# A change to a kernel

A Trainium2 kernel in raw Bass. Each change is traced through the code before it is run; then its result is given, and at the end why.

## The inputs

From the reference program:

~~~python
D_MODEL = 1024
BATCH = 1
SEQ = 256
DEPTH = 2
HEAD_DIM = 64
N_SB_HEADS = 12
SB_WIDTH = N_SB_HEADS * HEAD_DIM
N_MEM_HEADS = 4
MEM_WIDTH = N_MEM_HEADS * HEAD_DIM
MEM_TOKENS = 256
MIX_WIDTH = SB_WIDTH + MEM_WIDTH
POOL_WINDOWS = (2, 4, 8, 16)
N_POOL_GROUPS = len(POOL_WINDOWS)
POOL_WIDTH = SB_WIDTH
POOL_GROUP = POOL_WIDTH // N_POOL_GROUPS
D_FF = -(-8 * D_MODEL // (3 * 256)) * 256
SB_BLOCK = 128
N_A_LAYERS = DEPTH // 2
N_B_LAYERS = DEPTH - N_A_LAYERS
EPS = 1e-6
DEPTH_2 = 1
N_HEADS_A = 8
N_IDX_HEADS = 8
IDX_DIM = 32
TOPK_TOKENS = 256
N_HEADS_B = 8
N_KV_GROUPS_B = 2
HEADS_PER_GROUP = N_HEADS_B // N_KV_GROUPS_B
CMP_BLOCK = 32
CMP_STRIDE = 16
CMP_HIDDEN = 128
SLC_BLOCK = 64
N_SLC_BLOCKS = 16
WINDOW = 512
FORCED_SCORE = 1.0e4
N_BUCKETS = 32
MAX_DISTANCE = 128
D_FF_2 = 4 * D_MODEL
Q_BLOCK_A = 128
Q_BLOCK_B = 64
W_QA = N_HEADS_A * HEAD_DIM
W_KA = HEAD_DIM
W_VA = HEAD_DIM
W_QI = N_IDX_HEADS * IDX_DIM
W_KI = IDX_DIM
W_WI = N_IDX_HEADS
def setup_inputs(seed=0):
    out = dict(first_inputs(seed))
    for name, value in second_inputs(seed + 1).items():
        if name != "x":
            out[name + "_2"] = value
    return out
def setup_inputs(seed=0):
    import zlib
    import numpy as np
    out = dict(_drawn_inputs(seed))
    spreads = {}
    factors = {'mem_norm': 8.0,
     'kv_norm': 2.841,
     'b_norm_mix': 4.897,
     'norm_mix_2': 3.283,
     'cmp_pe_k_2': 8.0,
     'cmp_pe_v_2': 3.078,
     'norm_mlp_2': 3.141,
     'norm_final_2': 2.727}
    for name, (base, spread) in spreads.items():
        noise = np.random.default_rng([zlib.crc32(name.encode()), seed]).standard_normal(out[name].shape)
        drawn = base * np.exp(spread * noise) if base else spread * noise
        out[name] = __import__('jax').numpy.asarray(drawn.astype(out[name].dtype))
    for name, factor in factors.items():
        out[name] = (out[name] * factor).astype(out[name].dtype)
    return out
~~~

## The kernel

This version passes the check below. Parts that the changes do not touch are left out, as marked.

~~~python
import math
from contextlib import ExitStack
import numpy as np
import concourse.bass as bass
from concourse import mybir
S = 256
D = 1024
P = 128
KC = D // P
FF1 = 2816
FF2 = 4096
SB = 768
HD = 64
# ... lines 14 to 17 left out
NEG = -1.0e30
TAKEN = -3.0e38
TABLE_J0 = 255
PAD = 16
# ... lines 22 to 32 left out
U0, G0, EMPTIED_BY, PAIR = {}, {}, [], []
# ... lines 34 to 38 left out
    for _k in range(_g):
# ... lines 40 to 42 left out
for _n, _c, _g, _e in JOBS:
    for _k in range(_g):
        if _n in QUADS:
            PAIRS[G0[_n] + _k] = ((0, 1), (2, 3))[_k % 2]
        if _n in ("a_down", "b_down"):
            PAIR[G0[_n] + _k] = 2 + _k
            PAIRS[G0[_n] + _k] = (2 + _k,)
def emptied(g, engine):
    return EMPTIED_BY[:g + 1].count(engine)
GAMMAS = ["mem_norm", "a_norm_mix", "a_norm_ffn", "kv_norm", "b_norm_mix", "b_norm_ffn", "norm_mix_2",
          "norm_mlp_2", "final_norm"]
GCOL = {n: 8 * i for i, n in enumerate(GAMMAS)}
NGROW = 8 * len(GAMMAS) + SB // P
NORMS = ["a_mix", "mem", "a_ffn", "b_mix", "b_ffn", "final1", "mix2", "mlp2", "final2"]
NORM = {n: i for i, n in enumerate(NORMS)}
SET = {n: i for i, n in enumerate(["a_mix", "mem", "a_ffn", "b_mix", "b_ffn", "mix2", "branches", "mlp2"])}
HALF = {n: i for i, n in enumerate(["in", "a_out", "a_down", "q", "b_out", "b_down", "branch_a", "out2", "down2"])}
A0 = {"mem_a": 0, "mem_b": 4, "nsa": 8, "dsa": 24}
O0 = {"mem_a": 0, "sb": 2, "mem_b": 8, "nsa": 10, "dsa": 14}
def build(nc, A):
# ... lines 63 to 65 left out
    with ctx:
        def sem(name):
            return ctx.enter_context(nc.semaphore(name))
        first = (nc.sbuf_base + 511) // 512 * 512
        plan = {"at": 0}
        def place(name, cols, dt=fp32, at=None):
            if at is None:
                at = plan["at"]
                plan["at"] += cols
            return nc.alloc_sbuf_tensor_at(name, [P, cols], dt, offset=first + 4 * at)
# ... lines 76 to 81 left out
        m_hi = place("m_hi", KC * S, f32r)
        m_lo = place("m_lo", KC * S, f32r)
# ... lines 84 to 92 left out
        kvm = place("kvm", 2 * 2 * 512)
# ... lines 94 to 107 left out
        assert first + 4 * plan["at"] <= nc.sbuf_usable_end, (first + 4 * plan["at"], nc.sbuf_usable_end)
        cur = {"at": r1}
        def over(name, cols):
            t = place(name, cols, at=cur["at"])
            cur["at"] += cols
            assert cur["at"] <= r2, name
# ... lines 114 to 141 left out
        cur["at"] = r1
        strip = over("strip", 16 * 384)
        front = over("front", 2 * W_FRONT)
# ... lines 145 to 151 stand in the diff
        s_gact, s_gdve = sem("groups_emptied_act"), sem("groups_emptied_dve")
        s_x, s_mem, s_cst, s_pin, s_out = (sem(n) for n in ("x_loaded", "mem_loaded", "consts_loaded",
                                                                  "pool_loaded", "out_stored"))
# ... lines 155 to 162 left out
        s_blank, s_gw, s_rT0, s_rb0 = (sem(n) for n in ("window_blanks", "group_weights_split", "mixer_rms_turned",
                                                        "mixer_rms_rows"))
        s_ghi, s_glo = sem("grouped_hi"), sem("grouped_lo")
# ... lines 166 to 172 stand in the diff
        s_rTq, s_rbq = sem("query_rms_turned"), sem("query_rms_rows")
        s_sg, s_hb, s_ht, s_hhi, s_hlo = (sem(n) for n in ("gate_act", "hidden", "hidden_transposed",
                                                         "hidden_hi", "hidden_lo"))
# ... lines 176 to 202 left out
        def ch(t, c, n=1):
            return t[:, c * S:(c + n) * S]
        def chT(t, c, T):
            return t[:, c * S + T * P:c * S + (T + 1) * P]
        def bank(b, lo=0, hi=512):
            return ps[:, b, lo:hi]
        def both(t, cols, lo, n=512):
            return t[:, 0:2 * cols].rearrange("p (t n) -> p t n", t=2)[:, :, lo:lo + n]
        def pair_banks(q, lo=0, hi=512):
            return ps[:, 2 * q:2 * q + 2, lo:hi]
        def quad_banks(k, lo=0, hi=512):
            return ps[:, 4 * k:4 * k + 4, lo:hi]
        def slot(t, k, lo=0, hi=1024):
# ... lines 216 to 225 left out
        rst = {n: tiny[:, 160 + 2 * i:162 + 2 * i] for i, n in enumerate(NORMS + ["front"])}
        rms_rows = kvm[:, 0:S]
# ... lines 228 to 243 left out
        per = cw[0:32, 578:706]
        stack = cw[0:60, 706:736]
        acc = pb[0:60, 0:512]
        def x2(n, z=None):
            v = m_hi[:, 966 * n:966 * n + 960].rearrange("p (j z c) -> p j z c", j=16, z=2)
# ... lines 249 to 254 left out
        dup = kvm[:, 0:2 * 768]
        def prob_of(p, e, lo, hi):
            return prob[:, 768 * (p % 2) + 384 * e + lo:768 * (p % 2) + 384 * e + hi]
# ... lines 258 to 261 left out
        def mem_probs(stage, h, lo=0, hi=512):
            return memP[stage][:, 512 * h + lo:512 * h + hi]
        def mem_probsT(h, lo=0, hi=512):
# ... lines 265 to 272 stand in the diff
        def _(sp):
            def x_half(nb):
# ... lines 275 to 321 left out
            for j in range(2):
                load(U0["front_a"] + j, 0, A["front"][j * P:(j + 1) * P, :])
# ... lines 324 to 333 left out
        def _(pool):
# ... lines 335 to 347 left out
            for g, w in enumerate(WINDOWS):
                for t in range(w - 1):
                    blank(early[:, PAD * g + t:PAD * g + t + 1], float(w) / (t + 1))
            assert blanks[0] == N_BLANK
            pool.wait_ge(s_pin, 16)
            for n, (rows, part, at) in enumerate(GROUP_PARTS):
# ... lines 354 to 363 left out
            nc.gpsimd.memset(stage[0:16, 0:512], NEG).then_inc(s_tab, 1)
            pool.wait_ge(s_tab, 1)
            pool.wait_ge(s_tin, 16)
            for n, (lo, hi) in enumerate(BUCKETS):
# ... lines 368 to 379 left out
            for n, kv in enumerate(("k", "v")):
                pool.dma_start(per[16 * n:16 * n + 16, :], A[f"cmp_pe_{kv}_2"].rearrange("(j r) d -> j (r d)", r=2))\
                    .then_inc(s_ind, 16)
                pool.dma_start(w2[:, HD * n:HD * n + HD], A[f"cmp_w2_{kv}_2"]).then_inc(s_ind, 16)
# ... lines 384 to 388 left out
            pool.wait_ge(s_gact, emptied(G0["front"] + 1, "act"))
            copied(X_KC, C_KC + HD, -HD, HD)
            copied(X_VC, C_VC + HD, -HD, HD)
            pool.wait_ge(s_gact, emptied(G0["front"] + 2, "act"))
            copied(X_KA, C_KA, 0, HD)
            copied(X_KI, C_KI, 0, 32)
            copied(X_KS, C_KS + HD, -HD, HD)
            pool.wait_ge(s_gact, emptied(G0["front_rest"], "act"))
            copied(X_KW, C_KW + HD, -HD, HD)
            pool.wait_ge(s_sel, 1)
            for h in range(8):
                if h == 6:
                    pool.wait_ge(s_m, A0["nsa"] + 16)
                for T, (lo, hi) in enumerate(CAUSAL):
# ... lines 403 to 410 left out
        def _(act):
# ... lines 412 to 418 left out
            def split_hi(us, i=0, n=UNIT):
# ... lines 420 to 422 left out
                A_(ring(w_hi, us)[:, 0:n], ring(raw, us)[:, 0:n], ACT.Copy).then_inc(s_hi, 1)
# ... lines 424 to 432 left out
            def transposed_hi(k, dsts, banks):
                for r in banks:
                    act.wait_ge(s_tp, 4 * k + r + 1)
                    for j in range(2):
                        for g, hi in dsts:
                            c = 2 * r + j
                            src = bank(4 + r, S * j, S * j + S)
                            if g is None:
                                ins = A_(ch(hi, c), src, ACT.Copy)
                            else:
                                ins = A_(ch(hi, c), src, ACT.Copy, scale=gam[:, g + c:g + c + 1])
                    ins.then_inc(s_nhi, 1)
            def enter_norm(norm, prev, set_, dsts, following, rows_first=False, squares_first=False):
# ... lines 446 to 451 left out
                act.wait_ge(s_gdve, emptied(G0[prev], "dve"))
# ... lines 453 to 456 left out
                act.wait_ge(s_gdve, emptied(G0[prev] + 1, "dve"))
# ... lines 458 to 466 left out
            def mem_copy(stage, p):
                act.wait_ge(s_pt, A0[stage] + 2 * p + 1)
                A_(mem_probsT(2 * p), bank(MEM_L[p]), ACT.Copy).then_inc(s_ptc, 1)
            def mem_hi(stage, p):
                pair_hi((O0[stage] + p, 6 + p), s_pv, A0[stage] + 2 * p + 2, a_hi if stage == "mem_a" else m_hi)
# ... lines 472 to 478 stand in the diff
            def presplit(name):
                for j in range(2):
# ... lines 481 to 484 left out
            def empty_group(g, view, norm, func=ACT.Copy, hi=512):
# ... lines 486 to 488 left out
                ins.then_inc(s_gact, 1)
            k_x, k_m = SET["a_mix"], SET["mem"]
            to_a, to_m = [(GCOL["a_norm_mix"], a_hi)], [(GCOL["mem_norm"], m_hi)]
            def part_hi(n, us=0):
# ... lines 493 to 497 left out
                A_(w_hi[:, v], raw[:, v], ACT.Copy).then_inc(s_hi if n == 3 else s_inh, 1)
# ... lines 499 to 516 left out
            A_(root_rows[:, :], bank(4, 0, S), ACT.Copy).then_inc(s_rb0, 1)
            split_hi(U0["mem_a"])
            act.wait_ge(s_idn, 2)
            A_(ident_r[:, :], ident[:, :], ACT.Copy).then_inc(s_idr, 1)
# ... lines 521 to 528 left out
            empty_group(G0["mem_a"], both(kvm[:, 0:1024], 512, 0), "mem")
            def grouped_hi(c):
                act.wait_ge(s_grp, c + 1)
                g = 8 * len(GAMMAS) + c
                A_(ch(a_hi, c), bank(c % 2, 0, S), ACT.Copy, scale=gam[:, g:g + 1]).then_inc(s_ghi, 1)
            def q_copy(k, dst, b, scale):
                act.wait_ge(s_qk, k)
                A_(dst, bank(b), ACT.Copy, scale=scale).then_inc(s_qkc, 1)
            q_copy(1, mkTA[:, :], 5, 1.0)
            split_hi(U0["a_out"])
            for n in range(2):
                act.wait_ge(s_pool, 4 * n + 4)
                A_(pool_hi[:, 3 * S * n:3 * S * n + 3 * S].rearrange("p (c n) -> p c n", n=S),
                   windows(win_u)[:, 3 * n:3 * n + 3, PAD:], ACT.Copy).then_inc(s_poolh, 1)
# ... lines 543 to 556 left out
            empty_group(G0["mem_b"], both(kvm[:, 1024:2048], 512, 0), "mem")
# ... lines 558 to 560 left out
            def rms_rows_copy(n):
                act.wait_ge(s_rT, n)
                A_(rms_rows, bank(4, 0, S), ACT.Copy).then_inc(s_rb, 1)
            def corrections(job, counted, bs, b_of):
                if not isinstance(b_of, int) or b_of >= 2:
                    act.wait_ge(s_gdve, emptied(G0[job] - 1, "dve") + b_of - 1)
                A_(slices(slot(mlp_b, bs % 2)), quad_banks(bs % 2, S, 2 * S), ACT.Copy).then_inc(s_cor, 1)
            def gated_act(name, done, norm):
                def body(bs, i, entry=False):
# ... lines 570 to 581 left out
                    A_(h_hi[:, bass.ds(512 * bs + 1024 * i, 512)], slot(mlp_a, bs % 2, 512, 1024), ACT.Copy).then_inc(s_hhi, 1)
# ... lines 583 to 620 left out
            A_(rms_rows, bank(4, 0, S), ACT.Copy).then_inc(s_rbq, 1)
# ... lines 622 to 624 left out
            A_(sb_neg_r[:, :].rearrange("p (z n) -> p z n", z=2), sb_neg, ACT.Copy).then_inc(s_neg, 1)
# ... lines 626 to 644 left out
            def sb_weights(p):
# ... lines 646 to 648 left out
                A_(sbW[:, 768 * (p % 2):768 * (p % 2) + 768].rearrange("p (z n) -> p z n", z=2),
                   ps[:, SB_BANK[p % 3]:SB_BANK[p % 3] + 2, 0:384], ACT.Exp).then_inc(s_wt, 1)
            def sb_hi(p):
                pair_hi((O0["sb"] + p, p), s_sbpv, p + 1)
# ... lines 653 to 691 left out
            def cmp_copy(n):
                act.wait_ge(s_mm, U0[("cmp_k", "cmp_v")[n]] + 1)
                A_(acc[:, 256 * n:256 * n + 256], ps[0:60, 7, 256 * n:256 * n + 256], ACT.Copy).then_inc(s_acc, 1)
            def x2_hi(n):
                act.wait_ge(s_x2p, n + 1)
                A_(x2(n, 0), x2_tokens(n), ACT.Copy).then_inc(s_x2h, 1)
# ... lines 698 to 703 left out
            A_(peT, bank(4, 0, 32), ACT.Copy).then_inc(s_pec, 1)
# ... lines 705 to 709 left out
            q_copy(6, ch(TT, 8, 2), 4, 1.0)
            q_copy(7, ch(TT, 10, 2), 5, 1.0)
            cmp_copy(0)
            split_hi(U0["front_a"])
# ... lines 714 to 719 left out
            split_hi(U0["front_a"] + 1)
            act.wait_ge(s_gact, emptied(G0["front_rest"], "act"))
# ... lines 722 to 730 left out
            q_copy(8, ch(TT, 4, 2), 6, HD ** -0.5)
            q_copy(9, ch(TT, 6, 2), 5, HD ** -0.5)
            act.wait_ge(s_cmpp, 1)
            A_(kcmpT, bank(7, 0, 30), ACT.Copy)
            A_(vcmp, bank(7, 128, 256), ACT.Copy).then_inc(s_cmpc, 1)
            split_hi(U0["gates"] + 1)
            q_copy(10, ch(TT, 12, 2), 4, 1.0)
            front_block("front_a", 0, U0["front_a"] + 2, 0)
            q_copy(11, ch(TT, 14, 2), 7, 1.0)
            act.wait_ge(s_clm, 1)
            A_(pc_v, pc_v, ACT.Exp).then_inc(s_cex, 1)
            split_hi(U0["gates"] + 2)
            def gate_block(b):
                act.wait_ge(s_mm, U0["gates"] + 2 * b + 2)
# ... lines 745 to 750 stand in the diff
                        act.wait_ge(s_pt, a0 + 2 * p - 3 + e)
                        A_(probT_of(p - 2, e), bank(TB + e, 0, 384), ACT.Copy).then_inc(s_ptc, 1)
                if p < n:
                    for e in range(2):
                        a = a0 + 2 * p + e
                        act.wait_ge(s_m, a + 1)
                        for T, (lo, hi) in enumerate(CAUSAL):
                            v = prob_of(p, e, lo, hi)
# ... lines 759 to 761 left out
                if p == 0:
                    q_copy(12, ch(TT, 0, 2), 6, HD ** -0.5)
                if p == 1:
                    q_copy(13, ch(TT, 2, 2), 7, HD ** -0.5)
                    act.wait_ge(s_cpt, 1)
# ... lines 767 to 774 stand in the diff
            for n in (1, 0):
                v = both(gates, 2 * D, D * n, D)
# ... lines 777 to 784 left out
            def up2(bs, i, qs=(0, 1)):
# ... lines 786 to 791 left out
                A_(h_hi[:, bass.ds(1024 * bs + 2048 * i, 1024)], slot(mlp_a, bs % 2), ACT.Copy).then_inc(s_hhi, 1)
# ... lines 793 to 801 left out
            def last_squares(T):
                for n, (lo, hi) in enumerate(LAST_COLUMNS[T]):
                    act.wait_ge(s_xadd, 2 * T + n + 1)
                    A_(tok(kvm, D, T)[:, lo:hi], tok(x_sb, D, T)[:, lo:hi], ACT.Square, scale=D ** -0.5,
# ... lines 806 to 809 left out
            def last_rows(T):
# ... lines 811 to 813 left out
                A_(v, v, ACT.Copy, scale=rst["final2"][:, T:T + 1]).then_inc(s_fin2, 1)
# ... lines 815 to 819 left out
        def _(dve):
# ... lines 821 to 836 left out
            def inverse_rms(name, tile=None):
                at = slice(0, 2) if tile is None else slice(tile, tile + 1)
# ... lines 839 to 851 left out
            def transposed_lo(k, dsts, banks):
                for r in banks:
                    dve.wait_ge(s_nhi, 4 * k + r + 1)
                    for j in range(2):
                        for g, hi, lo in dsts:
                            c = 2 * r + j
                            src, h = bank(4 + r, S * j, S * j + S), ch(hi, c).bitcast(fp32)
                            if g is None:
                                ins = V.tensor_tensor(ch(lo, c), src, h, ALU.subtract)
                            else:
                                ins = V.scalar_tensor_tensor(ch(lo, c), src, gam[:, g + c:g + c + 1], h,
# ... lines 863 to 880 left out
            def enter_norm(norm, prev, units, set_, dsts, following, sum_first=False):
# ... lines 882 to 895 left out
                if following in ("a_gu", "b_gu"):
                    inverse_rms(norm).then_inc(s_rst, 1)
# ... lines 898 to 907 stand in the diff
                ins.then_inc(s_dve, 1)
                return chain[0]
            def mem_max(stage, h):
                dve.wait_ge(s_lg, A0[stage] + h + 1)
# ... lines 912 to 923 left out
            def mem_lo(stage, p):
                pair_lo((O0[stage] + p, 6 + p), *((a_hi, a_lo) if stage == "mem_a" else (m_hi, m_lo)))
# ... lines 926 to 935 left out
            to_a, to_m = [(GCOL["a_norm_mix"], a_hi, a_lo)], [(GCOL["mem_norm"], m_hi, m_lo)]
# ... lines 937 to 967 left out
            V.scalar_tensor_tensor(qTA[:, :].rearrange("p (z n) -> p z n", z=2),
                                   bank(right + 1).rearrange("p (z n) -> p z n", z=2), HD ** -0.5, rows_over(2),
                                   ALU.mult, ALU.mult).then_inc(s_gdve, 1)
            split_lo(U0["mem_a"] + 1)
            dve.wait_ge(s_gdve, emptied(G0["in"] + 1, "dve"))
# ... lines 973 to 982 left out
            ends = early[:, :].rearrange("p (g n) -> p g n", n=PAD)
            for sums, rows, c0, g in ((SA, slice(0, P), 0, 0), (SA, slice(0, 64), 1, 0),
                                      (SB_, slice(64, P), 1, 1), (SB_, slice(0, P), 2, 1)):
                v = sums[rows, c0:c0 + 4:3, PAD:2 * PAD]
                marked(V.tensor_tensor(v, v, ends[rows, g:g + 3:2], ALU.mult))
# ... lines 988 to 1001 left out
            def grouped_lo(c):
                dve.wait_ge(s_ghi, c + 1)
                g = 8 * len(GAMMAS) + c
                V.scalar_tensor_tensor(ch(a_lo, c), bank(c % 2, 0, S), gam[:, g:g + 1], ch(a_hi, c).bitcast(fp32),
# ... lines 1006 to 1028 left out
            def gated_dve(name, done, norm):
                def body(bs, i, entry=False):
# ... lines 1031 to 1041 left out
                    dve.wait_ge(s_gdve, emptied(G0[name] - 1, "dve") + b_of + 1)
# ... lines 1043 to 1155 left out
            def x2_assemble(n):
                dve.wait_ge(s_x2t, n + 1)
                for par in range(2):
                    for g in range(2):
                        z = S * (g ^ par)
                        src = ps[64 * par:64 * par + 64, 5 + n, z + par:z + par + 1]
# ... lines 1162 to 1178 left out
            dve.wait_ge(s_gact, emptied(G0["front"] + 2, "act"))
            V.tensor_scalar(wi.rearrange("p (t n) -> p t n", t=2), both(front, W_FRONT, C_WI, 8), (8 * 32) ** -0.5, None,
                            ALU.mult).then_inc(s_wi, 1)
            split_lo(U0["front_a"])
            def index_sum(h):
                dve.wait_ge(s_rl, h + 1)
                dve.wait_ge(*((s_ac, h) if h else (s_wi, 1)))
                for T, (lo, hi) in enumerate(CAUSAL):
# ... lines 1187 to 1198 left out
            split_lo(U0["front_a"] + 1)
            dve.wait_ge(s_gbe, 1)
            link(V.tensor_scalar(gb, gb, -NEG, 1.0, ALU.min, ALU.add))
# ... lines 1202 to 1216 left out
            n, a0 = len(CAUSAL_PAIRS), A0["nsa"]
            replaced = 0
            def top_found():
                if replaced:
                    dve.wait_ge(s_dve, replaced)
                for T, (lo, hi) in enumerate(CAUSAL):
                    ins = V.max(top8[:, 8 * T:8 * T + 8], sc[:, lo:hi])
                return marked(ins)
            def top_taken(found):
                dve.wait_ge(s_dve, found)
                for T, (lo, hi) in enumerate(CAUSAL):
# ... lines 1228 to 1231 left out
            for T, (lo, hi) in enumerate(CAUSAL):
# ... lines 1233 to 1237 left out
            for T in range(2):
                for odd in range(2):
                    v = pc[:, 256 * T:256 * T + 256].rearrange("p (h z n) -> p h z n", h=4, z=2)[:, :, odd, 0:15]
                    at = (8 + odd) * 384 + 224 + 128 * T
                    b_ = strip[:, at:at + 1]
                    b_ = bass.AP(b_.tensor, b_.offset, [b_.ap[0], [768, 4], [-16, 15]])
                    src = bank(5 + odd, 60 * T, 60 * T + 60).rearrange("p (h n) -> p h n", h=4)
                    ins = V.tensor_tensor(v, src, b_, ALU.add)
# ... lines 1246 to 1253 left out
            for _k in range(TOPS_AHEAD):
# ... lines 1255 to 1258 left out
            link(V.reciprocal(crec, csum))
            dve.wait_ge(s_gb, 1)
            link(V.tensor_tensor(crec.rearrange("p (t n) -> p t n", t=2), crec.rearrange("p (t n) -> p t n", t=2),
# ... lines 1262 to 1267 stand in the diff
                        a = a0 + 2 * p + e
                        if p >= 2:
# ... lines 1270 to 1280 stand in the diff
                    found = top_found()
                    if k + 1 < TOP_STEPS[p]:
# ... lines 1283 to 1287 left out
                if p < n:
                    inverted = []
                    for e in range(2):
                        dve.wait_ge(s_e, a0 + 2 * p + e + 1)
                        inverted.append(marked(V.reciprocal(rrec[e], rsum[e])))
                    for e in range(2):
                        dve.wait_ge(s_dve, inverted[e])
                        for T, (lo, hi) in enumerate(CAUSAL):
                            v, r = prob_of(p, e, lo, hi), rrec[e][:, T:T + 1]
                            if u["gate"] is None:
                                ins = V.tensor_scalar(v, v, r, None, ALU.mult)
                            else:
# ... lines 1300 to 1307 stand in the diff
                    dve.wait_ge(s_dve, replaced)
                    V.tensor_scalar(sel[:, 0:384], sc[:, 0:384], TAKEN, NEG, ALU.not_equal, ALU.mult).then_inc(s_sel, 1)
# ... lines 1310 to 1319 left out
            for nb in range(2):
# ... lines 1321 to 1324 left out
                dve.wait_ge(s_gdve, emptied(G0["branch_a"] + nb, "dve"))
# ... lines 1326 to 1333 left out
            def up2(bs, i, qs=(0, 1)):
# ... lines 1335 to 1342 left out
                dve.wait_ge(s_gdve, emptied(G0["up2"] - 1, "dve") + b_of + 1)
# ... lines 1344 to 1403 left out
        def _(pe):
            MM = nc.tensor.matmul
# ... lines 1406 to 1408 left out
            def pair_free(g, q):
                before = [h for h in range(g) if q in PAIRS[h]]
                if before:
                    e = EMPTIED_BY[before[-1]]
                    pe.wait_ge(s_gact if e == "act" else s_gdve, emptied(before[-1], e))
# ... lines 1414 to 1528 left out
            def x_flips(prev, nb):
                def call():
                    pe.wait_ge(s_gdve, emptied(G0[prev] + nb, "dve"))
# ... lines 1532 to 1551 left out
            def in_slices(us, c, nb, parts, which, start=False, stop=False):
                for s in range(4):
                    b = 2 * PAIR[G0["in"] + nb] + s // 2
                    at = D * (c % 2) + 512 * nb + P * s
                    ins = MM(bank(b, S * (s % 2), S * (s % 2) + S), ring(parts, us)[:, at:at + P], ch(which, c),
# ... lines 1557 to 1610 left out
            def grouped(c):
# ... lines 1612 to 1619 left out
                for pn, (x, w) in enumerate(((pool_hi, g_hi), (pool_hi, g_lo), (pool_lo, g_hi))):
                    for i, (n, at) in enumerate(blocks):
                        k, col = 3 * (c // 3) + n, 7 * P * (c // 3) + at
                        ins = MM(bank(c % 2, 0, S), w[:, col:col + P], x[:, S * k:S * k + S],
# ... lines 1624 to 1630 left out
            def mem_keys(l):
                return lambda c, T: kvm[:, 1024 * l + 512 * T + P * c:1024 * l + 512 * T + P * c + P]
            def mem_logits(stage, p, qT, mkT):
                for T in range(2):
                    for e in range(2):
                        r = slice(64 * e, 64 * e + 64)
                        ins = MM(bank(MEM_L[p] + e, S * T, S * T + S), qT[r, S * p + P * T:S * p + P * T + P],
                                 mkT[r, S * p:S * p + S], start=True, stop=True)
                        if T:
                            ins.then_inc(s_lg, 1)
# ... lines 1641 to 1653 left out
            def mem_values(stage, l, p):
                o = O0[stage] + p
                if o >= 2:
                    pe.wait_ge(s_olo, o - 1)
                pe.wait_ge(s_ptc, A0[stage] // 2 + p + 1)
                pe.wait_ge(s_ptd, A0[stage] // 2 + p + 1)
# ... lines 1660 to 1666 stand in the diff
            memory_piece(0)
            pe.wait_ge(s_gact, emptied(G0["mem_a"], "act"))
            two_chunks(5, mem_keys(0))
# ... lines 1670 to 1690 left out
            def mixed_a(c):
                if c >= 6:
                    pe.wait_ge(s_olo, c - 5)
            wide_job("a_out", 4, AH, need=mixed_a, inside=x_flips("a_out", 0))
            both_parts = a_both[:, :].rearrange("p (z c n) -> p z c n", z=2, n=S)
            def wide_slices(us, c, k, which):
                for s in which:
                    at = 512 * (c % 4) + P * s
                    ins = MM(bank(4 * k + s).rearrange("p (z n) -> p z n", z=2), ring(w_hi, us)[:, at:at + P], both_parts[:, :, c, :],
                             start=c == 0, stop=False)
                return ins
            def narrow_slices(us, c, k, which):
                for s in which:
                    at = 512 * (c % 4) + P * s
                    ins = MM(bank(4 * k + s, 0, S), ring(w_lo, us)[:, at:at + P], ch(a_hi, c), start=False, stop=c == KC - 1)
# ... lines 1706 to 1715 left out
            def first_block(name, set_, prev, turned=None):
                need, us, g = normed(set_), U0[name], G0[name]
                left = PAIR[G0[prev]]
                halves = [(2 * q, 2 * q + 1) for q in (left, 1 - left)]
                pair_free(g, left)
# ... lines 1721 to 1730 left out
                pair_free(g, 1 - left)
# ... lines 1732 to 1745 left out
            def blocks_loop(name, bs, i):
# ... lines 1747 to 1749 left out
                else:
                    pe.wait_ge(s_gdve, emptied(G0[name] - 1, "dve") + b_of - 1)
# ... lines 1752 to 1774 left out
            def b_round(r):
                pe.wait_ge(s_gact, emptied(G0["kv"] + 1, "act"))
# ... lines 1777 to 1827 left out
            def sb_values(p):
                o = O0["sb"] + p
                pe.wait_ge(s_wt, p + 1)
                pe.wait_ge(s_olo, o - 1)
                outs = [ps[64 * e:64 * e + 64, OB + o % 2, 0:S] for e in range(2)]
                for e in range(2):
                    v0 = SB + HD * (2 * p + e)
                    MM(outs[e], tok(kvB, 2 * SB, 0)[:, v0:v0 + HD], sb_half(sbW, p, e, 0, 256), start=True, stop=False)
                for e in range(2):
                    v0 = SB + HD * (2 * p + e)
# ... lines 1838 to 1869 left out
            pe.wait_ge(s_gdve, emptied(G0["q"], "dve"))
# ... lines 1871 to 1876 left out
            def out_piece(c):
# ... lines 1878 to 1882 left out
                pe.wait_ge(s_olo, O0["sb"] + c + 1)
                out_columns(c // 2, 0, (c % 2,))
            for p in range(5):
                sb_sums(p)
                if p == 1:
                    pe.wait_ge(s_gdve, emptied(G0["q"] + 1, "dve"))
# ... lines 1889 to 1909 left out
            pe.wait_ge(s_olo, O0["mem_b"])
# ... lines 1911 to 1914 left out
            pe.wait_ge(s_olo, O0["nsa"])
# ... lines 1916 to 1926 left out
            def cmp_flips():
                pe.wait_ge(s_gact, emptied(G0["front"] + 1, "act"))
# ... lines 1929 to 1955 left out
            def index_products(four):
                if four:
                    pe.wait_ge(s_rl, 4)
                    pe.wait_ge(s_gact, emptied(G0["front_rest"], "act"))
                else:
                    pe.wait_ge(s_gact, emptied(G0["front"] + 2, "act"))
                for T, (lo, hi) in enumerate(CAUSAL):
                    for q in range(4):
                        r = slice(32 * q, 32 * q + 32)
                        c0 = S * (8 + four) + P * T
                        ins = MM(bank(INDEX_BANK[4 * four + q], lo, hi), TT[r, c0:c0 + P], TT[r, 11 * S:11 * S + hi - lo],
# ... lines 1967 to 1975 left out
            def index_inputs():
                pe.wait_ge(s_gact, emptied(G0["front"] + 2, "act"))
# ... lines 1978 to 1983 left out
            def cmp_kv():
                pe.wait_ge(s_gel, 1)
                for q in range(4):
                    MM(ps[32 * q:32 * q + 32, 7, 0:30], w2[:, 32 * (q % 2):32 * (q % 2) + 32], gel[:, 0:30],
                       start=True, stop=True)
                for g in range(2):
                    for q in range(4):
                        ins = MM(ps[32 * q:32 * q + 32, 7, P + HD * g:P + HD * g + HD], cw[:, 30 + 15 * g:62 + 15 * g],
                                 w2[:, HD:2 * HD], start=True, stop=True)
                ins.then_inc(s_cmpp, 1)
            def q_head(slot0, h, T):
                return TT[64 * (h % 2):64 * (h % 2) + 64, S * (slot0 + h // 2) + P * T:S * (slot0 + h // 2) + P * T + P]
            def cmp_logits():
                pe.wait_ge(s_cmpc, 1)
                pe.wait_ge(s_qkc, 9)
                for T in range(2):
                    for h in range(8):
                        c0 = 60 * T + 15 * (h // 2)
                        r = slice(64 * (h % 2), 64 * (h % 2) + 64)
                        ins = MM(bank(5 + h % 2, c0, c0 + 15), q_head(4, h, T),
# ... lines 2004 to 2013 left out
            def front_a_piece(n):
                us, g = U0["front_a"] + n // 4, G0["front_a"]
# ... lines 2016 to 2022 left out
            def gate_piece(n):
                u, k = n // 4, n % 4
                us, g = U0["gates"] + u, G0["gates"] + u // 2
                if n % 8 == 0:
                    group_free(g)
                if k == 0:
                    pe.wait_ge(s_lo, us + 1)
                ins = mult_pieces(us, [(4 * (u % 2) + k, 2 * PAIR[g], 512, 512 * k)], AH, 0, KC - 1)
                if k == 3:
                    ins.then_inc(s_mm, 1)
            for b in range(3):
                group_free(G0["front"] + b)
                for q in range(2):
                    block_unit(U0["front"] + 2 * b + q, 0, q, G0["front"] + b, AH,
                               before={(0, 0): {2: x_flips("b_down", 1)}, (2, 0): {2: cmp_flips, 3: cmp_flips_exchanged}}.get((b, q)),
# ... lines 2038 to 2063 left out
            front_a_piece(7)
            keys(7, C_KW, X_KW, 6)
            pe.wait_ge(s_idr, 1)
# ... lines 2067 to 2081 stand in the diff
                    pe.wait_ge(s_p, a0 + 2 * p + e + 1)
                    for c in range(3):
                        ins = nc.tensor.transpose(bank(TB + e, P * c, P * c + P), prob_of(p, e, P * c, P * c + P),
                                                  ident[:, :])
                    ins.then_inc(s_pt, 1)
            def pair_values(p):
# ... lines 2088 to 2096 stand in the diff
                        q0 = 32 * (h % 4)
                        MM(outs[e], vcmp[q0:q0 + 15, HD * (h // 4):HD * (h // 4) + HD],
                           pct[q0:q0 + 15, S * (h // 4):S * (h // 4) + S], start=True, stop=False)
                for e in range(2):
                    MM(outs[e], v[0], probT_of(p, e)[:, 0:S], start=u["first"] and not u["cmp"], stop=False)
                for e in range(2):
                    MM(outs[e][:, P:S], v[1], probT_of(p, e)[:, S:S + P], start=False, stop=u["last"])\
                        .then_inc(s_pv, 1)
# ... lines 2105 to 2138 stand in the diff
            pe.wait_ge(s_olo, O0["dsa"] + 4)
            def mix_flips(nb):
                def call():
# ... lines 2142 to 2167 left out
    of = np.where(n < 16, n, np.minimum(large, 31))
# ... lines 2169 to 2174 left out
MEM_OUT = {0: 6, 1: 4, 8: 6, 9: 4}
CAUSAL = ((0, 128), (128, 384))
# ... lines 2177 to 2179 left out
def units_of(o0, chunk0, heads):
    out = []
    for h, branches in enumerate(heads):
        for n, b in enumerate(branches):
            end = h % 2 == 1 and n == len(branches) - 1
            out.append({"bias": None, "sel": False, "gate": None, "cmp": False, "head": h, "first": n == 0,
                        "last": n == len(branches) - 1, "pair": (o0 + h // 2, h % 2 == 0 and n == 0),
                        "end": (o0 + h // 2, chunk0 + h // 2) if end else None, **b})
    return out
CAUSAL_PAIRS = []
for _h in range(0, 8, 2):
    _out = O0["nsa"] + _h // 2
    CAUSAL_PAIRS += [
        {"head": _h, "bias": 8 + _h, "gate": 8 + _h, "sel": False, "cmp": True, "q": 4,
         "k": (12 + _h // 4, 13 - _h // 4),
         "v": C_VS + HD * (_h // 4), "out": _out, "first": True, "last": False, "end": None},
        {"head": _h, "bias": 8 + _h, "gate": 16 + _h, "sel": False, "cmp": False, "q": 4,
         "k": (14 + _h // 4, 15 - _h // 4),
         "v": C_VW + HD * (_h // 4), "out": _out, "first": False, "last": True, "end": (_out, 4 + _h // 2)}]
for _h in range(0, 8, 2):
# ... lines 2200 to 2212 stand in the diff
    i = np.arange(P)
    le = (i[:, None] < i[None, :]).astype(np.float32)
    one = np.ones((P, P), np.float32)
    tri = -(i[:, None] >= i[None, :]).astype(np.float32)
    neg = np.where(le > 0, 0.0, NEG).astype(np.float32)
# ... lines 2218 to 2220 left out
    for g, w in enumerate((2, 4, 8, 16)):
        m = ((t[None, :] - t[:, None] >= 0) & (t[None, :] - t[:, None] < w)) / np.minimum(t + 1, w)[None, :]
        pool[:, :, g, :] = (m - np.eye(S)).reshape(2, P, S)
    causal = np.where(t[None, :] <= t[:, None], 0.0, NEG).astype(np.float32)
# ... lines 2225 to 2277 left out
~~~

## The check

Each version is built for the chip and then run in the instruction-level simulator with its race detector on. The run must end, and the outputs must be finite and agree with the reference within bounds. A version can fail by a data race, a semaphore race, a deadlock, NaN or inf, wrong values, a read of memory that it has not written, or a refusal by the build. The simulator fills memory that was never written with NaN and refuses most reads of bytes that still belong to an earlier tile.

## Change 1, to the kernel above

~~~diff
--- before.py
+++ after.py
@@ -145,7 +145,7 @@
         TT = over("TT", 16 * S)
         prob = over("prob", 2 * 2 * 384)
         ps = ctx.enter_context(nc.psum_tensor("ps", [P, 8, 512], fp32))
-        L0, TB, OB = 4, 6, 2
+        TB, OB = 6, 2
         s_raw = [sem(f"raw_loaded{i}") for i in range(NRAW)]
         s_xl, s_inl, s_inh, s_ino = sem("x_left_loaded"), sem("first_half_loaded"), sem("first_parts_hi"), sem("first_parts_lo")
         s_hi, s_lo, s_mm = sem("hi_split"), sem("lo_split"), sem("unit_multiplied")
@@ -166,7 +166,7 @@
         s_qk, s_qkc = sem("qk_transposed"), sem("qk_copied")
         s_lg, s_m, s_e, s_p = sem("logits"), sem("row_max"), sem("exps"), sem("probs")
         s_pt, s_ptc, s_pv = sem("probs_transposed"), sem("probsT_copied"), sem("values_mixed")
-        s_ohi, s_olo = sem("pair_hi"), sem("pair_lo")
+        s_ohi, s_olo, s_lb = sem("pair_hi"), sem("pair_lo"), sem("shared_bank_logits")
         s_z, s_abs, s_sbe, s_sbl, s_tri, s_wt, s_sbpv = (sem(n) for n in ("sb_scores", "sb_negated", "sb_log1p",
             "sb_softplus", "sb_summed", "sb_weights", "sb_mixed"))
         s_neg, s_ptd = sem("sb_mask_rounded"), sem("probsT_copied_dve")
@@ -265,8 +265,13 @@
             return (pb, pt)[h // 2][:, 512 * (h % 2) + lo:512 * (h % 2) + hi]
         def sb_half(t, p, e, lo=0, hi=384):
             return t[:, 768 * (p % 2) + 384 * e + lo:768 * (p % 2) + 384 * e + hi]
-        def out_bank(o):
-            return MEM_OUT[o] if o in MEM_OUT else 2 + o % 2
+        def out_of(o):
+            if o >= O0["nsa"]:
+                return bank(OB, S * (o % 2), S * (o % 2) + S)
+            return bank(MEM_OUT[o] if o in MEM_OUT else OB + o % 2, 0, S)
+        def logits_of(p, e, T):
+            b, at = LOGITS_AT[p % 2][e][T]
+            return bank(b, at, at + P * (T + 1))
         block = ctx.enter_context(nc.Block())
         PASSES = ((0, 0), (0, 1), (1, 0))
         @block.sync
@@ -472,7 +477,7 @@
             def pair_hi(end, sem_, val, into=m_hi):
                 o, c = end
                 act.wait_ge(sem_, val)
-                A_(ch(into, c), bank(out_bank(o), 0, S), ACT.Copy).then_inc(s_ohi, 1)
+                A_(ch(into, c), out_of(o), ACT.Copy).then_inc(s_ohi, 1)
             act.wait_ge(s_gamT, 1)
             A_(gam[:, 0:NGROW], bank(0, 0, NGROW), ACT.Copy).then_inc(s_gam, 1)
             act.wait_ge(s_gam, 1)
@@ -745,6 +750,9 @@
                 empty_group(G0["gates"] + b, both(gates, 2 * D, 512 * b), "front")
             n, a0 = len(CAUSAL_PAIRS), A0["nsa"]
             for p in range(n + 3):
+                if p >= 4 and p % 2 == 0:
+                    for end in ends_of(p - 4):
+                        pair_hi(end, s_pv, a0 + 2 * p - 4)
                 if 2 <= p < n + 2:
                     act.wait_ge(s_pv, a0 + 2 * p - 6)
                     for e in range(2):
@@ -767,8 +775,6 @@
                     A_(pct[:, :], bank(6), ACT.Copy).then_inc(s_cptc, 1)
                 if p in GATE_EMPTY:
                     gate_block(GATE_EMPTY[p])
-                if p >= 3 and CAUSAL_PAIRS[p - 3]["end"] is not None:
-                    pair_hi(CAUSAL_PAIRS[p - 3]["end"], s_pv, a0 + 2 * p - 4)
                 if p in GATE_SPLIT:
                     split_hi(U0["gates"] + GATE_SPLIT[p])
             act.wait_ge(s_gact, emptied(G0["gates"] + 3, "act"))
@@ -898,10 +904,10 @@
                 split_lo(U0[following] + 2)
                 if following not in ("a_gu", "b_gu"):
                     inverse_rms(norm).then_inc(s_rst, 1)
-            def pair_lo(end, hi=m_hi, lo=m_lo):
+            def pair_lo(end, hi=m_hi, lo=m_lo, his=0):
                 o, c = end
-                dve.wait_ge(s_ohi, o + 1)
-                V.tensor_tensor(ch(lo, c), bank(out_bank(o), 0, S), ch(hi, c).bitcast(fp32),
+                dve.wait_ge(s_ohi, max(o + 1, his))
+                V.tensor_tensor(ch(lo, c), out_of(o), ch(hi, c).bitcast(fp32),
                                 ALU.subtract).then_inc(s_olo, 1)
             def marked(ins):
                 chain[0] += 1
@@ -1262,6 +1268,10 @@
                                  gb.rearrange("p (t n) -> p t n", t=2)[:, :, 0:8], ALU.mult))
             V.tensor_tensor(pc_v, pc_v, per_row(crec), ALU.mult).then_inc(s_cp, 1)
             for p in range(n + 3):
+                if p >= 4 and p % 2 == 0:
+                    ends = ends_of(p - 4)
+                    for end in ends:
+                        pair_lo(end, his=ends[-1][0] + 1)
                 if p < n:
                     u = CAUSAL_PAIRS[p]
                     for e in range(2):
@@ -1270,11 +1280,11 @@
                             dve.wait_ge(s_pt, a - 3)
                         if u["sel"]:
                             dve.wait_ge(s_selb, u["bias"] + e + 1)
-                        dve.wait_ge(s_lg, a + 1)
+                        dve.wait_ge(s_lg, a0 + 2 * (p if p < 2 else p | 1) + 2)
                         for T, (lo, hi) in enumerate(CAUSAL):
                             b0 = 384 * (u["bias"] + e) + TABLE_J0 + 128 * T
                             b_ = sel_strip(u["bias"] + e, lo, hi) if u["sel"] else strip[:, b0:b0 - (hi - lo):-1]
-                            ins = V.tensor_tensor_reduce(prob_of(p, e, lo, hi), bank(L0 + e, lo, hi), b_, -1.0, -NEG,
+                            ins = V.tensor_tensor_reduce(prob_of(p, e, lo, hi), logits_of(p, e, T), b_, -1.0, -NEG,
                                                          ALU.add, ALU.min, nmax[e][:, T:T + 1])
                         ins.then_inc(s_m, 1)
                 for k in range(TOP_STEPS.get(p, 0)):
@@ -1300,8 +1310,6 @@
                                 g = 24 * T + u["gate"] + e
                                 ins = V.tensor_scalar(v, v, r, gb[:, g:g + 1], ALU.mult, ALU.mult)
                         ins.then_inc(s_p, 1)
-                if p >= 3 and CAUSAL_PAIRS[p - 3]["end"] is not None:
-                    pair_lo(CAUSAL_PAIRS[p - 3]["end"])
                 if p in TOP_STEPS:
                     replaced = top_taken(found)
                 if p == max(TOP_STEPS):
@@ -1660,7 +1668,7 @@
                 for M in range(2):
                     for e in range(2):
                         v0 = 1024 * l + 512 * M + 256 + HD * (2 * p + e)
-                        ins = MM(ps[64 * e:64 * e + 64, out_bank(o), 0:S], kvm[:, v0:v0 + HD],
+                        ins = MM(out_of(o)[64 * e:64 * e + 64], kvm[:, v0:v0 + HD],
                                  mem_probsT(2 * p + e, S * M, S * M + S), start=(M == 0), stop=(M == 1))
                         if M:
                             ins.then_inc(s_pv, 1)
@@ -2067,15 +2075,23 @@
             n, a0 = len(CAUSAL_PAIRS), A0["nsa"]
             def pair_logits(p):
                 u = CAUSAL_PAIRS[p]
-                if p:
+                if p < 2 or p % 2 == 0:
                     pe.wait_ge(s_m, a0 + 2 * p)
-                for T, (lo, hi) in enumerate(CAUSAL):
-                    for e in range(2):
-                        k0 = S * u["k"][e]
-                        k_ = TT[64 * e:64 * e + 64, k0:k0 + hi - lo]
-                        ins = MM(bank(L0 + e, lo, hi), q_head(u["q"], u["head"] + e, T), k_, start=True, stop=True)
-                        if T:
-                            ins.then_inc(s_lg, 1)
+                def product(e, T):
+                    k0 = S * u["k"][e]
+                    return MM(logits_of(p, e, T), q_head(u["q"], u["head"] + e, T),
+                              TT[64 * e:64 * e + 64, k0:k0 + P * (T + 1)], start=True, stop=True)
+                if p % 2 == 0:
+                    product(0, 1).then_inc(s_lb, 1)
+                    product(1, 0)
+                    product(1, 1).then_inc(s_lg, 1)
+                    product(0, 0).then_inc(s_lg, 1)
+                else:
+                    product(0, 0)
+                    product(1, 0)
+                    product(0, 1).then_inc(s_lg, 1)
+                    pe.wait_ge(s_lb, p // 2 + 1)
+                    product(1, 1).then_inc(s_lg, 1)
             def pair_transposes(p):
                 pe.wait_ge(s_ptc, a0 + 2 * p - 4)
                 for e in range(2):
@@ -2088,9 +2104,9 @@
                 u = CAUSAL_PAIRS[p]
                 o, v = u["out"], [tok(front, W_FRONT, T)[:, u["v"]:u["v"] + HD] for T in range(2)]
                 pe.wait_ge(s_ptc, a0 + 2 * p - 2)
-                if u["first"]:
-                    pe.wait_ge(s_olo, o - 1)
-                outs = [ps[64 * e:64 * e + 64, OB + o % 2, 0:S] for e in range(2)]
+                if p % 2 == 0:
+                    pe.wait_ge(s_olo, o)
+                outs = [out_of(o)[64 * e:64 * e + 64] for e in range(2)]
                 if u["cmp"]:
                     for e in range(2):
                         h = u["head"] + e
@@ -2105,34 +2121,35 @@
             gate_piece(0)
             pe.wait_ge(s_clr, 1)
             pe.wait_ge(s_qkc, 10)
+            pe.wait_ge(s_gact, emptied(G0["front_a"], "act"))
             pair_logits(0)
             gate_piece(1)
             gate_piece(2)
-            pe.wait_ge(s_gact, emptied(G0["front_a"], "act"))
             queries(6, C_QA)
             pe.wait_ge(s_qkc, 11)
             pair_logits(1)
             gate_piece(3)
             gate_piece(4)
             queries(7, C_QA + 256)
-            pair_logits(2)
             gate_piece(5)
             cmp_transposes()
             gate_piece(6)
+            gate_piece(7)
+            pair_logits(2)
+            pair_logits(3)
             pe.wait_ge(s_cptc, 1)
             pe.wait_ge(s_qkc, 13)
-            left = list(range(7, 32))
-            for p in range(n):
+            for p in range(0, n, 2):
                 pair_transposes(p)
-                first, then = PIECES.get(p, (2, 0))
-                for _k in range(first):
-                    gate_piece(left.pop(0))
+                gate_piece(8 + 2 * p)
+                pair_transposes(p + 1)
+                for k in range(3):
+                    gate_piece(9 + 2 * p + k)
                 pair_values(p)
-                for _k in range(then):
-                    gate_piece(left.pop(0))
-                if p + 3 < n:
-                    pair_logits(p + 3)
-            assert not left
+                pair_values(p + 1)
+                if p + 4 < n:
+                    pair_logits(p + 4)
+                    pair_logits(p + 5)
             pe.wait_ge(s_olo, O0["dsa"])
             pe.wait_ge(s_m, a0 + 2 * n)
             wide_job("branch_b", 2, MH, c0=4)
@@ -2200,13 +2217,15 @@
     _out = O0["dsa"] + _h // 2
     CAUSAL_PAIRS.append({"head": _h, "bias": _h, "gate": None, "sel": True, "cmp": False, "q": 0, "k": (10, 10), "v": C_VA,
                          "out": _out, "first": True, "last": True, "end": (_out, _h // 2)})
+def ends_of(p):
+    return [u["end"] for u in CAUSAL_PAIRS[p:p + 2] if u["end"] is not None]
 FRONT_BLOCKS = (2, 3, 1)
 INDEX_BANK = (3, 6, 4, 5, 0, 6, 4, 5)
-GATE_EMPTY = {2: 0, 5: 1, 9: 2, 13: 3}
+GATE_EMPTY = {1: 0, 5: 1, 9: 2, 13: 3}
 GATE_SPLIT = {1: 3, 3: 4, 5: 5, 7: 6, 9: 7, 10: 8, 11: 9}
 TOP_STEPS = {p: 1 for p in range(6)}
 TOPS_AHEAD = 2
-PIECES = {0: (1, 0), 1: (3, 0), 2: (3, 0)}
+LOGITS_AT = ((((4, 0), (3, 0)), ((5, 0), (5, 256))), (((4, 128), (4, 256)), ((5, 128), (3, 256))))
 assert TOPS_AHEAD + sum(TOP_STEPS.values()) == S // 4 // 8
 def _constants():
     import math
~~~

### Trace

1. Hunks in order.
 - `L0` is removed; `TB, OB = 6, 2`.
 - New semaphore `s_lb`.
 - `out_bank` becomes `out_of`: outputs o >= 10 all live in bank 2, columns 256*(o%2). `logits_of` reads `LOGITS_AT`.
 - `pair_hi` uses `out_of`.
 - ACT loop: the `pair_hi` calls move to the start of even p >= 4, for the ends of pairs p-4 and p-3.
 - `pair_lo` gains `his`.
 - DVE loop: `pair_lo` moves likewise, the `s_lg` wait covers two pairs from p=2, and `s_m` reads `logits_of`.
 - `mem_values` uses `out_of`.
 - PE `pair_logits` is reordered, with `s_lb`; `pair_values` waits `s_olo, o` on even p; the main PE loop goes by pairs of pairs and the `front_a` wait moves up.
 - Tables: `ends_of`, `GATE_EMPTY[1]`, `LOGITS_AT`; `PIECES` goes.

2. Numbers. n = 8 + 4 = 12 and a0 = 8. Outputs: pairs 2j and 2j+1 give 10+j for j<4; pairs 8..11 give 14..17.

3. Do the logits overlap in PSUM? Bank 3: even e0 T1 at 0:256, odd e1 T1 at 256:512. Bank 4: even e0 T0 0:128, odd e0 128:256 and 256:512. Bank 5: even e1 0:128 and 256:512, odd e1 128:256. All are disjoint and within 512. Every product has `start=True, stop=True`, so clearing the bank's bits harms no sum. Widths P*(T+1) are 128 and 256, equal to hi-lo in `CAUSAL`.

4. Can two row tiles meet in one bank? Head e contracts on partitions 64e..64e+63. Bank 4 takes only e=0 and bank 5 only e=1. Bank 3 takes both: even `product(0,1).then_inc(s_lb, 1)` and odd `product(1,1)`. The latter is preceded by `pe.wait_ge(s_lb, p // 2 + 1)`: p=1 waits 1, p=3 waits 2, p=11 waits 6, against six increments in all. From odd p to p+1, the wait `s_m, a0 + 2 * p` means DVE has read the odd logits, so they had landed.

5. PE write against DVE read in banks 3 to 5. p=0: DVE waits s_lg >= a0+2, the last product of pair 0; `pair_logits(1)` waits s_m >= a0+2, so DVE is finished. p=1: DVE waits a0+4. p=2: DVE waits a0+2*3+2 = a0+8, so pairs 2 and 3 are both complete before the first read; p=3 waits the same. `pair_logits(4)` waits s_m >= a0+8. Last: p=10 waits a0+24, the total. The products without an s_lg increment precede one in the same pair, and the Trainium skill's TensorE page says matmuls complete in program order.

6. Earlier owners of banks 3 to 5. Bank 3 held index head 0; `pe.wait_ge(s_rl, 4)` in `index_products` follows that read. If `front_a` is in banks 2 and 3, the moved wait `s_gact, emptied(G0["front_a"], "act")` now precedes `pair_logits(0)`. Banks 4 and 5 stay under `s_qkc, 10` and `s_clr, 1`. Does the moved wait block? ACT runs `front_block("front_a", ...)` after `q_copy(10)` and before `q_copy(11)`; the printed `front_a_piece(7)` and `keys(7, ...)` stand before the wait on PE, and ACT does not need pair 0 there on the printed lines.

7. Bank 2 shared by two outputs. Could a start clear a sum in progress? Pairs 0 and 1 accumulate o=10 consecutively; o=11 starts at pair 2, after s_olo >= 11. Pair 9 starts o=15 after pair 8's last product, and only bits are cleared, so finished o=14 data stay. The two heads write different quadrants.

8. Bank 2 between engines. Even p waits s_olo >= o: 10, 11, 12, 13, 14, 16 for p = 0, 2, 4, 6, 8, 10, so every earlier output has been read. ACT reads at p=12 with s_pv >= a0+20 (pairs 0..9), thus not during pair 9's writes; at p=14 with a0+24. ACT against DVE: at p=12 DVE waits s_ohi >= max(15, 16) = 16, both halves done before any subtraction. A single end waits o+1, and the next ACT read needs s_pv increments that PE gives only after s_olo. No two engines overlap here. The last loop trip is p=14, so outputs 16 and 17 are covered.

9. Deadlock, start. PE: `pair_logits(1)` needs only DVE's maxima of pair 0. Pieces 0..7 come before `pair_logits(2)`, which waits s_m a0+4; DVE needs ACT's exps of pair 0, which need no later PE work. Does `gate_block(0)` at ACT p=1 hang? It waits for units 0 and 1, pieces 0..7, all issued ahead of PE's `s_cptc` and `s_qkc, 13` waits. Piece 8's bank wait needs that emptying, which therefore arrives.

10. Middle, PE p=4. `pair_transposes(4)` needs pair 3's `s_ptc` (ACT p=5), which needs s_pv of pair 1. Piece 16 needs group 1 emptied, also ACT p=5: pieces 8..15 came at PE p=0 and 2, and logits 5 were issued at the end of PE p=0. `pair_transposes(5)` needs ACT p=6, whose opening `pair_hi` wants pairs <= 3. `pair_values(4)` needs s_olo 12, from DVE p=6; DVE p=5 needs exps of pair 5, available. `pair_logits(8)` needs s_m through pair 7: DVE p=6 and 7 want s_pt of pairs 4 and 5, already issued. Nothing closes a cycle.

11. Last, PE p=10. Transposes of 11 need `s_ptc` of pair 10 (ACT p=12), after `pair_hi` for s_pv a0+20, given by PE p=8. `GATE_EMPTY[13]` needs piece 31, placed before `pair_values(10)`. Pieces: 8+2p, then 9+2p..11+2p, give 8..31 exactly. Could `split_hi` at ACT p=11 (unit 9) wait for piece 31? Before the change piece 31 also came after `pair_transposes(11)`, so a ring wait on unit 7 would already have stopped that passing version; a wait on unit 6 (piece 27, PE p=8) is served before ACT p=11. The ring's own lines are left out.

12. Probability buffers. `probT_of(p-2)` is written after s_pv a0+2p-6, pair p-4 done, and `prob` after s_pt of p-2. Reordered transposes keep `s_ptc, a0 + 2 * p - 4`, so banks 6 and 7 are free; `pair_values` still waits for its own copies.

13. Remaining: `gate_block(0)` now writes `gates` at ACT p=1 rather than 2. What `gates` may overlay is left out, so no fault can be shown. `cmp_transposes` no longer follows `pair_logits(2)`; that s_m wait did not order `q_copy(12)`, which comes after the exps, so it was not the guard of bank 6. `out_of(o)[64 * e:64 * e + 64]` is a plain partition slice; `ends` is rebound only after its printed use.

14. Weighing: the riskiest accesses are the two row tiles in bank 3, closed by `pe.wait_ge(s_lb, p // 2 + 1)`, and the shared bank 2, closed by `s_olo, o` and `his`. No fault was found on the printed lines; the residual risk is the earlier gate emptying and unseen ring waits. The forecast is a pass.

Verdict before the run: it passes the check (chance of passing: 82 in 100).

### Result

The version passed the check. It also gave the right result on a Trainium2 chip.

## Why change 1 passed

A near version failed with a data race:

~~~text
PsumBankConflict: PSUM bank conflict (core 0): PE WRITE(ps) and the earlier PE WRITE(ps) both use PSUM bank 3, partitions 0-31, and nothing orders them: the earlier instruction is PE instruction #3519 and engine PE is only synchronized with PE instructions through #3478. PSUM collision: two Tensor Engine matmuls from different row tiles (stationary operands at SBUF partitions 0 and 64, tiling mode 64x128) write the same PSUM bank quadrant (partitions 0-127 and 0-127) without ordering. The PE array runs different row tiles of one tiling mode concurrently; on trn2 this is NRT error 1004 (PSUM_COLLISION) at 4 or more fp32 columns per matmul and silently wrong sums at 1-2 columns.
[cut]
~~~

From that version to this one:

~~~diff
--- before.py
+++ after.py
@@ -167,5 +167,5 @@
         s_lg, s_m, s_e, s_p = sem("logits"), sem("row_max"), sem("exps"), sem("probs")
         s_pt, s_ptc, s_pv = sem("probs_transposed"), sem("probsT_copied"), sem("values_mixed")
-        s_ohi, s_olo = sem("pair_hi"), sem("pair_lo")
+        s_ohi, s_olo, s_lb = sem("pair_hi"), sem("pair_lo"), sem("shared_bank_logits")
         s_z, s_abs, s_sbe, s_sbl, s_tri, s_wt, s_sbpv = (sem(n) for n in ("sb_scores", "sb_negated", "sb_log1p",
             "sb_softplus", "sb_summed", "sb_weights", "sb_mixed"))
@@ -1281,5 +1281,5 @@
                         if u["sel"]:
                             dve.wait_ge(s_selb, u["bias"] + e + 1)
-                        dve.wait_ge(s_lg, a + 1 if p < 2 else a0 + 2 * (p | 1) + 2)
+                        dve.wait_ge(s_lg, a0 + 2 * (p if p < 2 else p | 1) + 2)
                         for T, (lo, hi) in enumerate(CAUSAL):
                             b0 = 384 * (u["bias"] + e) + TABLE_J0 + 128 * T
@@ -2078,11 +2078,19 @@
                 if p < 2 or p % 2 == 0:
                     pe.wait_ge(s_m, a0 + 2 * p)
-                for T, (lo, hi) in enumerate(CAUSAL):
-                    for e in range(2):
-                        k0 = S * u["k"][e]
-                        k_ = TT[64 * e:64 * e + 64, k0:k0 + hi - lo]
-                        ins = MM(logits_of(p, e, T), q_head(u["q"], u["head"] + e, T), k_, start=True, stop=True)
-                        if T:
-                            ins.then_inc(s_lg, 1)
+                def product(e, T):
+                    k0 = S * u["k"][e]
+                    return MM(logits_of(p, e, T), q_head(u["q"], u["head"] + e, T),
+                              TT[64 * e:64 * e + 64, k0:k0 + P * (T + 1)], start=True, stop=True)
+                if p % 2 == 0:
+                    product(0, 1).then_inc(s_lb, 1)
+                    product(1, 0)
+                    product(1, 1).then_inc(s_lg, 1)
+                    product(0, 0).then_inc(s_lg, 1)
+                else:
+                    product(0, 0)
+                    product(1, 0)
+                    product(0, 1).then_inc(s_lg, 1)
+                    pe.wait_ge(s_lb, p // 2 + 1)
+                    product(1, 1).then_inc(s_lg, 1)
             def pair_transposes(p):
                 pe.wait_ge(s_ptc, a0 + 2 * p - 4)
~~~

The riskiest spot is PSUM bank 3. `LOGITS_AT` puts head 0's T=1 logits of an even pair at columns 0:256 and head 1's T=1 logits of the following odd pair at 256:512. Their stationary operands come from `q_head`, at partitions 0 and 64, so they are different row tiles.

The rule is printed in the message: different row tiles of one tiling mode run concurrently and may not write the same bank quadrant without ordering; the TensorE page of the Trainium skill has the first part and the PSUM page the second. Disjoint columns do not help. Only odd pairs from 3 on lack an `s_m` wait, so pairs such as 2 and 3 are the likely ones reported; the message does not name the pair.

In the near version, from pair 2 on, product (0,1) of the even pair and (1,1) of the odd pair had no wait between them. Now `product(0, 1).then_inc(s_lb, 1)` goes first in the even pair and `pe.wait_ge(s_lb, p // 2 + 1)` stands before the odd pair's `product(1, 1)`.

From an odd pair to the next even one, `pe.wait_ge(s_m, a0 + 2 * p)` orders them.

The new order also ends even pairs with `product(0, 0)`. DVE therefore waits for both increments in pairs 0 and 1 too, `(p if p < 2 else p | 1)`; in pair 0 the old `a + 1` could pass before (0,0) had landed. That failure was not run.

The trace in hindsight. The forecast was right, and step 4 decided it: bank 3 takes both row tiles, with six `s_lb` increments against waits of 1, 2 and 6 at p = 1, 3 and 11. Recounted, they hold, as do the waits of steps 5, 8, 10 and 11.

Step 9 is false where it says `pair_logits(1)` "needs only DVE's maxima of pair 0": it also needs `s_lb` 1 and follows `pe.wait_ge(s_qkc, 11)`. Both are met, so nothing changes.

Steps 6, 11 and 13 rest partly on left-out lines: the banks of `front_a`, the ring's waits, and what `gates` overlays. The pass shows that none of these fails in the simulator; the chip gave the right result too.

To carry over. When a repacking of PSUM puts matmuls of one tiling mode with stationary operands at different row tiles into one bank quadrant, check that each such pair has a completion wait or an explicit drain between them, even on the same engine and in disjoint columns. When products are reordered, check that the reader's count still covers the last one it reads.
